# A change to a kernel

A Trainium2 kernel in raw Bass. Each change is traced through the code before it is run; then its result is given, and at the end why.

## The inputs

From the reference program:

~~~python
D_MODEL = 1024
BATCH = 1
SEQ = 128
DEPTH = 1
DEC_BATCH = 1
DEC_SEQ = 512
PAST_LEN = 128
GRID_W = 64
EPS = 1e-6
HY_CH = 512
HY_SHORT = 3
HY_EMB = 33
HY_FILT_HID = 64
HY_MIN_DECAY = math.log(1e-2) / 1.5
HY_MAX_DECAY = math.log(1e-2) / 0.3
GLA_HEADS = 4
GLA_DK = 64
GLA_DV = 128
GLA_KEY = GLA_HEADS * GLA_DK
GLA_VAL = GLA_HEADS * GLA_DV
GLA_RANK = 16
GLA_GATE_NORM = 16.0
GLA_CHUNK = 64
MIX_W = HY_CH + GLA_VAL
IN_COLS = 3 * HY_CH + 2 * GLA_KEY + 2 * GLA_VAL + 2 * GLA_RANK
PEER_HEADS = 8
PEER_NKEYS = 128
PEER_EXPERTS = PEER_NKEYS * PEER_NKEYS
PEER_DQ = 256
PEER_TOPK = 16
PEER_BLOCK = 128
kernel_name = "hyena_gla_peer_diffusion_step"
~~~

The reference program's inputs, by name, type and shape:

~~~text
x_prompt: float32 [1, 128, 1024]
x_sample: float32 [1, 512, 1024]
state_gla: float32 [1, 1, 2, 4, 64, 128]
c: float32 [1, 1024]
c_ctx: float32 [1024]
w_ada: float32 [1, 1024, 6144]
b_ada: float32 [1, 6144]
norm_pre1: float32 [1, 1024]
norm_post1: float32 [1, 1024]
norm_pre2: float32 [1, 1024]
norm_post2: float32 [1, 1024]
w_in: float32 [1, 1024, 3104]
hy_conv_w: float32 [1, 3, 1536]
hy_conv_b: float32 [1, 1536]
hf_w1: float32 [1, 33, 64]
hf_b1: float32 [1, 64]
hf_w2: float32 [1, 64, 64]
hf_b2: float32 [1, 64]
hf_w3: float32 [1, 64, 1024]
hf_freq: float32 [1, 64]
hy_bias: float32 [1, 512]
gla_w2_f: float32 [1, 16, 256]
gla_b_f: float32 [1, 256]
gla_w2_b: float32 [1, 16, 256]
gla_b_b: float32 [1, 256]
gla_norm: float32 [1, 128]
w_out: float32 [1, 1024, 1024]
peer_wq: float32 [1, 1024, 2048]
peer_keys: float32 [1, 8, 2, 128, 128]
peer_u: float32 [1, 16384, 1024]
peer_v: float32 [1, 16384, 1024]
~~~

## The kernel

This version passes the check below. Parts that the changes do not touch are left out, as marked.

~~~python
import math
from contextlib import ExitStack
import numpy as np
import concourse.bass as bass
from concourse import mybir
ALU = mybir.AluOpType
ACT = mybir.ActivationFunctionType
AX_X = mybir.AxisListType.X
F32 = mybir.dt.float32
F32R = mybir.dt.float32r
U32 = mybir.dt.uint32
BF16 = mybir.dt.bfloat16
P = 128
D = 1024
KD = D // P
LP, LS = 128, 512
T = LP + LS
TH = T // 2
NT = T // P
HY = 512
CT = HY // P
SHORT = 3
ROW = 64
EMB, HID = 33, 64
DK, DV, HEADS = 64, 128, 4
RANK = 16
LRB = 32
LRM = LRB + RANK
GATE_NORM = 16.0
EPS = 1e-6
W_V, W_OG, W_QK, W_LR = 2048, 2560, 1536, 3072
PH, NKEYS, TOPK = 8, 128, 16
HP = 2 * PH
HK = PH * TOPK
NBLK = 128
KiB = 1024
NEG = -3.0e38
C_BADA = 0
# ... lines 39 to 42 left out
C_CW = C_POST2 + KD
C_CB = C_CW + SHORT * 3 * CT
C_HB = C_CB + 3 * CT
C_GB = C_HB + CT
C_ALL = C_GB + 4
NADA = 12
ADA_1, ADA_2 = 4, 10
BLK_A = 48
QUADS = [3, 3, 2] * 4
RING = 8
GRP = 4
POOL_QUADS = [sum(QUADS[:b + 1]) - 1 for b in range(len(QUADS))]
MIX_ORDER = [("mix", 0), ("mix", 1), ("mix", 2), ("turn", 0), ("mix", 3), ("turn", 1), ("mix", 4), ("turn", 2),
             ("turn", 3), ("ada", 10), ("turn", 4), ("ada", 11)]
EO = ("Ec", "Oc", "Es", "Os")
FT = LS // 2 // P
KD_1 = 2
KV_ORDER = [(0, "f"), (0, "b"), (1, "f"), (4, "b"), (2, "f"), (3, "b"), (3, "f"), (2, "b")]
def seq_of(tile):
    return 0 if tile == 0 else 1
def bass_hybrid_layer(nc, x, cvec, w_ada, w_in, w_out, w_q, cols, hfcols, hf_w1, hf_w2, hf_w3,
                      gla_w2, gnorm, state, keys_t, u_t, v_tab, zfeat, decay, tab_fwd, tab_inv, tab_p,
                      masks, ident_d, iota_d, out, out_state):
    a_dram = nc.dram_tensor("gelu_scratch", [NBLK, P, T], F32, kind="Internal").ap()
    g_dram = nc.dram_tensor("gate_scratch", [NBLK, P, T], F32, kind="Internal").ap()
    ctx = ExitStack()
    with ctx:
        base = 17 * KiB
        def at(name, kib, shape, dt=F32):
            return nc.alloc_sbuf_tensor_at(name, shape, dt, offset=int(base + kib * KiB))
        def sem(name):
            return ctx.enter_context(nc.semaphore(name))
# ... lines 75 to 106 left out
        la = at("la", 138, [P, 4, T])
        bc = at("bc", 128, [P, 4, T])
        eq = at("eq", 158, [P, 4, T])
        ek = at("ek", 168, [P, 4, T])
        keT = at("keT", 178, [P, NT, 4, 128])
        am = at("am", 138, [P, 2, 2, 512])
        s_cur = at("s_cur", 188, [P, 2, 2, 128])
        spd = at("spd", 20, [P, 2, 4, 2, 2, 128])
        o_sb = at("o_sb", 148, [P, NT, 512])
        osq = at("osq", 146, [P, HEADS, DV])
        lr_sb = at("lr_sb", 178, [LRM, T])
        mix_sb = at("mix_sb", 148, [P, NT, D])
        diag = at("diag", 168, [P, 2, 512])
        sq_scr = at("sq_scr", 172, [P, D])
        h2T = at("h2T", 128, [P, KD, T])
        scores = at("scores", 148, [P, NT, HP, NKEYS])
        keysT = at("keysT", 188, [P, HP, NKEYS])
        qbuf = at("qbuf", 28, [P, 2, T])
        qwhi = at("qwhi", 128, [P, 2, KD, 128], F32R)
        qwlo = at("qwlo", 136, [P, 2, KD, 128], F32R)
        srep = at("srep", 128, [P, NKEYS])
        crep = at("crep", 128.5, [P, 256])
        cand = at("cand", 129.5, [P, PH, 16, 16])
        oneh = at("oneh", 137.5, [P, HK, 16])
        cols_hk = at("cols_hk", 28, [P, 4, T])
        uraw = at("uraw", 80, [P, 4, KD, 128])
        uhi = at("uhi", 96, [P, 2, KD, 128], F32R)
        ulo = at("ulo", 104, [P, 2, KD, 128], F32R)
        aout = at("aout", 112, [P, 4, T])
        eB = at("eB", 122, [P, RING, 128], BF16)
        eA = at("eA", 124, [P, 3, RING, 128], BF16)
        g3col = at("g3col", 130, [P, T])
        iota_b = at("iota_b", 132.5, [P, 128], BF16)
        part = at("part", 133, [P, 2, 128], BF16)
        rest = at("rest", 133.5, [P, 128])
        eBp = at("eBp", 134, [P, 2, 4, 128], BF16)
        jcur = at("jcur", 138, [P, 128])
        gst = at("gst", 139, [P, 2, 128, 64])
        gin = at("gin", 28, [P, 4, T])
        yacc = at("yacc", 38, [P, NT, D])
        whi = [at("whi0", 122, [P, GRP, T], F32R), at("whi1", 58, [P, GRP, T], F32R)]
        wlo = [at("wlo0", 132, [P, GRP, T], F32R), at("wlo1", 68, [P, GRP, T], F32R)]
        vhi = [at("vhi0", 142, [P, GRP, D], F32R), at("vhi1", 78, [P, GRP, D], F32R)]
        vlo = [at("vlo0", 158, [P, GRP, D], F32R), at("vlo1", 94, [P, GRP, D], F32R)]
        vraw = at("vraw", 174, [P, 4, D])
        ain = at("ain", 190, [P, 4, T])
        place = [203 * KiB]
        def small(name, shape, dt=F32):
            n = int(np.prod(shape[1:])) * 4
            t = nc.alloc_sbuf_tensor_at(name, shape, dt, offset=base + place[0])
            place[0] += (n + 31) // 32 * 32
            return t
        ident = small("ident", [P, 128])
        iota = small("iota", [P, 128])
        colv = small("colv", [P, C_ALL])
        mod = small("mod", [P, 6 * KD, 2])
        scale1 = small("scale1", [P, KD, 2])
        scale2 = small("scale2", [P, KD, 2])
        gcol = small("gcol", [P, 2, KD, 2])
        cs = small("cs", [P, KD, 2])
        cin = small("cin", [P, KD, 2])
        stat = small("stat", [P, 4, 24])
        er = small("er", [P, 4, NT])
        ones_m = small("ones_m", [P, 128])
        assert base + place[0] <= 229344, place
        w_lr = at("w_lr", 70, [P, KD, LRM])
        tabp = at("tabp", 199, [P, 4, 128])
        hbend = at("hbend", 201, [P, 4, NT])
        mask = at("mask", 201.25, [P, 2, 128])
        hfc = at("hfc", 202.25, [HID, 3])
        fw1 = at("fw1", 197, [EMB, HID])
        fw2 = at("fw2", 197.5, [HID, HID])
        modrow = at("modrow", 36, [2, 2, 512])
        zf = at("zf", 60, [EMB, T])
        ft = at("ft", 64, [HID, 2, T])
        gw2 = at("gw2", 183, [LRM, 256])
        gnrow = at("gnrow", 202.5, [P, 128])
        st_out = at("st_out", 36, [P, 2, 2, 128])
        sval = at("sval", 28 + 10.5, [P, HP, 16])
        sidx = at("sidx", 128 - 1, [P, HP, 16], U32)
        selw = at("selw", 188, [P, NT, 3, HK])
        work = at("work", 198, [P, 6, HK])
        itopf = at("itopf", 201, [P, HP, 16])
        ps = ctx.enter_context(nc.psum_tensor("ps", [P, 8, 512], F32))
        order = ["fa_p", "fa_s", "ada0", "fb_p", "fb_s", "ada1", "adc0", "ada2"]
        order += [f"fc{t}{d}" for t in range(NT) for d in "fb"]
        order += ["adc1", "ada3", "adc2", "adc3"]
        def spectra(name, f0, f1):
            return [f"{name}{f}{d}" for f in range(f0, f1) for d in (EO if f else "cs")]
        order += spectra("kd", 0, KD_1)
        order += ["tr1_p0", "tr1_p1"] + [f"tr1_{k}" for k in range(KD)]
        order += spectra("kd", KD_1, 1 + FT)
        order += [f"hy{c}{s}" for c in range(3 * CT) for s in "ps"]
        order += [f"v{t}" for t in range(NT)]
        order += [f"zt{t}" for t in range(NT)]
        order += spectra("zd", 0, 1 + FT)
        order += ["lrp", "lrs"]
        order += [f"qk{c}{s}" for c in (0, 1) for s in "ps"]
        order += [f"yi{c}{s}" for c in range(CT) for s in "ps"]
        order += [f"qk{c}{s}" for c in (2, 3) for s in "ps"]
        order += [f"la{j}{s}" for j in range(4) for s in "ps"]
        for i in range(ADA_1, ADA_2):
            order += [f"ada{i}"] + ([f"adc{i - 1}"] if i > ADA_1 else [])
        order += [f"adc{ADA_2 - 1}"]
        order += [f"og{t}" for t in range(NT)]
        order += [f"kT{c}" for c in range(NT)]
        order += [f"kv{c}{d}" for c, d in KV_ORDER]
        for c in range(NT):
            order += [f"at{c}0", f"at{c}1"] + ([f"o{c - 1}"] if c else [])
        order += [f"o{NT - 1}"]
        order += [f"gr0{s}{h}" for s in range(2) for h in range(2)]
        order += ["ot0", "mx00"] + [f"ot{c}" for c in range(1, NT)] + ["mx10"]
        for kind, t in MIX_ORDER[1:]:
            order += {"mix": [f"mx0{t}", f"mx1{t}"], "turn": [f"tr2_{t}0", f"tr2_{t}1"], "ada": [f"ada{t}"]}[kind]
        order += ["adc10", "adc11"]
        for h in range(HP):
            order += [f"q{h}p", f"q{h}s"]
            if h == 0:
                order += [f"gr1{s}{h_}" for s in range(2) for h_ in range(2)]
            else:
                order += [f"sc{h-1}p", f"sc{h-1}s"]
        order += [f"sc{HP-1}p", f"sc{HP-1}s"]
        unit = {u: n for n, u in enumerate(order)}
        assert len(unit) == len(order)
        bank_full = sem("bank_full")
        drained = [sem(f"drained{b}") for b in range(8)]
        def bank(u, a=0, b=512):
            return ps[:, unit[u] % 8, a:b]
        def wait_bank_free(eng, u):
            if unit[u] >= 8:
                eng.wait_ge(drained[unit[u] % 8], unit[u] // 8)
        def wait_unit(eng, u):
            eng.wait_ge(bank_full, unit[u] + 1)
        def drain_of(u):
            return drained[unit[u] % 8]
        def wait_drained(eng, u):
            eng.wait_ge(drained[unit[u] % 8], unit[u] // 8 + 1)
        ld_small = sem("ld_small")
        ld_filt = sem("ld_filt")
        ld_dec = sem("ld_dec")
        ld_x = sem("ld_x")
        ld_tab = sem("ld_tab")
        ld_lr = sem("ld_lr")
        ld_gw = sem("ld_gw")
        ld_state = sem("ld_state")
        ld_xr = sem("ld_xr")
        ld_keys = sem("ld_keys")
        w_landed = [sem(f"w_landed{i}") for i in range(3)]
        const_ready = sem("const_ready")
        w_lr_clear = sem("w_lr_clear")
        cs_ready = sem("cs_ready")
        modrow_ready = sem("modrow_ready")
        f_arg = sem("f_arg")
        f_sin = sem("f_sin")
        kpm_ready = sem("kpm_ready")
        kcs_ready = sem("kcs_ready")
        ssq1 = sem("ssq1")
        ms1 = sem("ms1")
        rt1 = sem("rt1")
        xn_ready = sem("xn_ready")
        z_ready = sem("z_ready")
        hyc1 = sem("hyc1")
        y_ready = sem("y_ready")
        hy_done = sem("hy_done")
        ax_ready = sem("ax_ready")
        ln_done = sem("ln_done")
        hb_ready = sem("hb_ready")
        bc_ready = sem("bc_ready")
        er_ready = sem("er_ready")
        exp_done = sem("exp_done")
        qe_ready = sem("qe_ready")
        am_ready = sem("am_ready")
        am_used = sem("am_used")
        sp_ready = sem("sp_ready")
        spd_zero = sem("spd_zero")
        st_out_ready = sem("st_out_ready")
        o_ssq = sem("o_ssq")
        o_ms = sem("o_ms")
        o_rt = sem("o_rt")
        o_ready = sem("o_ready")
        gate_ready = sem("gate_ready")
        diag_ready = sem("diag_ready")
        mix_ssq = sem("mix_ssq")
        mix_ms = sem("mix_ms")
        mix_rt = sem("mix_rt")
        x1_ready = sem("x1_ready")
        x1_ssq = sem("x1_ssq")
        x1_ms = sem("x1_ms")
        x1_rt = sem("x1_rt")
        xn2_ready = sem("xn2_ready")
        h2_ready = sem("h2_ready")
        h2hi_ready = sem("h2hi_ready")
        h2lo_ready = sem("h2lo_ready")
        qwhi_ready = sem("qwhi_ready")
        qwlo_ready = sem("qwlo_ready")
        st_done = sem("st_done")
        seq_dve = sem("seq_dve")
        seq_act = sem("seq_act")
        loads = []
        loads += [("ada", i) for i in range(ADA_1)] + [("in", 0), ("in", 512), ("in", 1024), ("in", W_V), ("in", W_QK)]
        loads += [("ada", i) for i in range(ADA_1, ADA_2)] + [("in", W_OG), ("out", 0), ("out", 512)]
        loads += [("ada", i) for i in range(ADA_2, NADA)]
        loads += [("q", 512 * i) for i in range(4)]
        wslot = {l: n for n, l in enumerate(loads)}
        def last_unit(l):
            kind, i = l
            if kind == "ada":
                return f"ada{i}"
            if kind == "out":
                return f"mx{i // 512}{NT - 1}"
            if kind == "q":
                return f"q{i // P + 3}s"
            return {0: "hy3s", 512: "hy7s", 1024: "hy11s", W_V: f"v{NT - 1}", W_OG: f"og{NT - 1}", W_QK: "qk3s"}[i]
        def wtile(l):
            return wring[:, wslot[l] % 3]
        def wait_w(eng, l):
            eng.wait_ge(w_landed[wslot[l] % 3], 16 * (wslot[l] // 3 + 1))
        scols = slice(LP, T)
        def seq_cols(s):
            return (0, LP) if s == "p" else (LP, T)
        g_stored = [sem(f"g_stored{b}") for b in range(2)]
        a_stored = [sem(f"a_stored{b}") for b in range(4)]
# ... lines 329 to 360 left out
        NB_BODY_A, NB_BODY_B = 4, len(QUADS)
        IT_A, IT_B = BLK_A // NB_BODY_A, T // P
        BLK_C = BLK_A + IT_B * NB_BODY_B
        BLK_G = NBLK - 2 * GRP
        BLK_L = BLK_C + 7
# ... lines 366 to 368 left out
        def loop(eng, n, body, *more):
            body(0, True, *more)
            with eng.Fori(1, n) as it:
                body(it, False, *more)
        def y_bank(uu):
            return (4 + uu % 5) % 8
        block = ctx.enter_context(nc.Block())
        @block.sync
        def _(sp_):
            def small_load(dst, src, s):
                sp_.dma_start(dst, src).then_inc(s, 16)
# ... lines 380 to 387 left out
            def load_w(l):
                kind, i = l
                n = wslot[l]
                if n >= 3:
                    wait_unit(sp_, last_unit(loads[n - 3]))
                src, c0 = {"ada": (w_ada, 512 * i), "in": (w_in, i), "out": (w_out, i), "q": (w_q, i)}[kind]
                sp_.dma_start(wtile(l), src.rearrange("(k p) n -> p k n", p=P)[:, :, c0:c0 + 512]
                              ).then_inc(w_landed[n % 3], 16)
# ... lines 396 to 427 left out
            def load_u(n, slot):
                sp_.dma_start(uraw[:, slot], u_t[bass.ds(n, 1)].rearrange("o p k e -> p (o k) e")
                              ).then_inc(u_landed[slot], 16)
            def store_a(n, slot):
                sp_.wait_ge(gelu_done, n + 1)
                sp_.dma_start(a_dram[bass.ds(n, 1)].rearrange("o p t -> p (o t)"), aout[:, slot]
                              ).then_inc(a_stored[slot], 16)
# ... lines 435 to 437 left out
            def step_a(it, first, b0, nb, last):
                for b in range(nb):
                    n = it * nb + b + b0
                    store_a(n, b % 4)
                    if not last:
                        sp_.wait_ge(uhi_ready, n + 1)
                        sp_.wait_ge(ulo_ready, n + 1)
                        load_u(n + 4, b % 4)
            loop(sp_, IT_A, lambda it, first: step_a(it, first, 0, NB_BODY_A, False))
            HALF = NB_BODY_B // 2
            def store_g(c, half, part_):
                ii = slice(64 * part_, 64 * part_ + 64)
                sp_.dma_start(g_dram.rearrange("i p (c t) -> c p i t", t=64)[bass.ds(c, 1)]
                              .rearrange("o p i t -> (o p) i t")[:, ii], gst[:, half, ii]).then_inc(g_stored[half], 16)
# ... lines 452 to 506 left out
        def _(pe):
            def rows(t):
                return slice(t * P, (t + 1) * P)
            def transposes(u, pieces):
                wait_bank_free(pe, u)
                for j, a in enumerate(pieces):
                    last = pe.transpose(bank(u, j * P, (j + 1) * P), a, ident[:])
                last.then_inc(bank_full, 1)
            def both(up, us, m, pieces, wait=None):
                wait_bank_free(pe, up)
                wait_bank_free(pe, us)
                n = len(pieces)
                for j, (w, ap, as_) in enumerate(pieces):
                    p_ = pe.matmul(bank(up, 0, LP)[0:m], w, ap, start=(j == 0), stop=(j == n - 1))
                    s_ = pe.matmul(bank(us)[0:m], w, as_, start=(j == 0), stop=(j == n - 1))
                    if j == n - 1:
                        p_.then_inc(bank_full, 1)
                s_.then_inc(bank_full, 1)
            def ada(i):
                u = f"ada{i}"
                wait_w(pe, ("ada", i))
                wait_bank_free(pe, u)
                for k in range(KD):
                    last = pe.matmul(bank(u)[0:2], cs[:, k, :], wtile(("ada", i))[:, k, :], start=(k == 0), stop=(k == KD - 1))
                last.then_inc(bank_full, 1)
            def ada_cols(i):
                u = f"adc{i}"
                pe.wait_ge(modrow_ready, i + 1)
                wait_bank_free(pe, u)
                for c in range(4):
                    last = pe.transpose(bank(u, 2 * c, 2 * c + 2), modrow[:, i % 2, c * P:(c + 1) * P], ident[0:2, 0:2])
                last.then_inc(bank_full, 1)
# ... lines 539 to 584 left out
            for k in range(KD):
                wait_drained(pe, f"tr1_{k}")
            for c in range(3 * CT):
                l = ("in", 512 * (c // 4))
                if c % 4 == 0:
                    wait_w(pe, l)
                both(f"hy{c}p", f"hy{c}s", P,
                     [(wtile(l)[:, k, (c % 4) * P:(c % 4 + 1) * P], hT[:, k, 0:LP], hT[:, k, LP:T]) for k in range(KD)])
            def by_token(name, l):
                wait_w(pe, l)
                for t in range(NT):
                    u = f"{name}{t}"
                    wait_bank_free(pe, u)
                    for k in range(KD):
                        last = pe.matmul(bank(u), hT[:, k, rows(t)], wtile(l)[:, k, :], start=(k == 0), stop=(k == KD - 1))
                    last.then_inc(bank_full, 1)
            by_token("v", ("in", W_V))
            pe.wait_ge(z_ready, CT)
            for t in range(NT):
                n0 = LP + (t - 1) % 2 * 2 * P + (t - 1) // 2
                pos = slice(n0, n0 + 2 * P - 1, 2) if t else rows(0)
                transposes(f"zt{t}", [z[:, c, pos] for c in range(CT)])
            for t in range(NT):
                wait_drained(pe, f"zt{t}")
            spectrum("zd", lambda t: zt[:, t], lambda t: zt[:, t], 0, 1 + FT)
            pe.wait_ge(ld_lr, 16 * 5)
            both("lrp", "lrs", LRM, [(w_lr[:, k, :], hT[:, k, 0:LP], hT[:, k, LP:T]) for k in range(KD)])
            def q_and_k(c):
                both(f"qk{c}p", f"qk{c}s", P,
                     [(wtile(("in", W_QK))[:, k, c * P:(c + 1) * P], hT[:, k, 0:LP], hT[:, k, LP:T]) for k in range(KD)])
            wait_w(pe, ("in", W_QK))
            for c in (0, 1):
                q_and_k(c)
            pe.wait_ge(y_ready, 1 + FT)
            for c in range(CT):
                cc = slice(c * P, (c + 1) * P)
                up, us = f"yi{c}p", f"yi{c}s"
                wait_bank_free(pe, up)
                pe.matmul(bank(up, 0, LP), Yc[:, 0, cc], tabp[:, 2], start=True, stop=False)
                pe.matmul(bank(up, 0, LP), Yn[:, 0, cc], tabp[:, 3], start=False, stop=True).then_inc(bank_full, 1)
                wait_bank_free(pe, us)
                for o in range(2):
                    half = bank(us, o * (LS // 2), (o + 1) * (LS // 2))
                    for f in range(FT):
                        pe.matmul(half, Yc[:, 1 + FT * o + f, cc], tabi[:, f, 0, o], start=(f == 0), stop=False)
                        last = pe.matmul(half, Yn[:, 1 + FT * o + f, cc], tabi[:, f, 1, o], start=False, stop=(f == FT - 1))
                last.then_inc(bank_full, 1)
            for c in (2, 3):
                q_and_k(c)
            pe.wait_ge(ld_gw, 32)
            for u in ("lrp", "lrs"):
                wait_drained(pe, u)
            for j in range(4):
                r = slice(LRB * (j // 2), LRB * (j // 2) + RANK)
                both(f"la{j}p", f"la{j}s", P, [(gw2[r, (j % 2) * P:(j % 2 + 1) * P], lr_sb[r, 0:LP], lr_sb[r, LP:T])])
            for i in range(ADA_1, ADA_2):
                ada(i)
                if i > ADA_1:
                    ada_cols(i - 1)
            ada_cols(ADA_2 - 1)
            by_token("og", ("in", W_OG))
            pe.wait_ge(qe_ready, 1)
            for c in range(NT):
                transposes(f"kT{c}", [ek[:, j, rows(c)] for j in range(4)])
            for c in range(NT):
                wait_drained(pe, f"kT{c}")
            for t in range(NT):
                wait_drained(pe, f"v{t}")
            for c, d in KV_ORDER:
                u = f"kv{c}{d}"
                wait_bank_free(pe, u)
                for kt in range(2):
                    last = pe.matmul(bank(u, kt * 256, kt * 256 + 256), keT[:, c, "fb".index(d) * 2 + kt, :],
                                     v_sb[:, c, kt * 256:kt * 256 + 256], start=True, stop=True)
                last.then_inc(bank_full, 1)
            def chunk_out(c):
                u = f"o{c}"
                pe.wait_ge(am_ready, c + 1)
                if c == 0:
                    pe.wait_ge(sp_ready, 1)
                wait_bank_free(pe, u)
                for kt in range(2):
                    pair = bank(u, 256 * kt, 256 * kt + 256)
                    if c:
                        for j in range(2):
                            pe.matmul(pair, eq[:, 2 * j + kt, rows(c)], spd[:, j, c - 1, kt].rearrange("p x e -> p (x e)"),
                                      start=(j == 0), stop=False, skip_group_check=True)
                    for h in (2 * kt, 2 * kt + 1):
                        hc = slice(h * P, (h + 1) * P)
                        last = pe.matmul(bank(u, h * P, (h + 1) * P), am[:, c % 2, 0, hc], v_sb[:, c, hc],
                                         start=(c == 0), stop=True, skip_group_check=True)
                last.then_inc(bank_full, 1)
            for c in range(NT):
                for x in range(2):
                    u = f"at{c}{x}"
                    r = slice(64 * x, 64 * x + 64)
                    wait_bank_free(pe, u)
                    for q in range(4):
                        last = pe.matmul(bank(u, q * P, (q + 1) * P), ek[r, q, rows(c)], eq[r, q, rows(c)],
                                         start=True, stop=True)
                    last.then_inc(bank_full, 1)
                if c:
                    chunk_out(c - 1)
            chunk_out(NT - 1)
            def gate_rows(g):
                for n in range(4):
                    u = f"gr{g}{n // 2}{n % 2}"
                    pe.wait_ge(diag_ready, 4 * g + n + 1)
                    wait_bank_free(pe, u)
                    pe.matmul(bank(u), ones_m[:], diag[:, n % 2], start=True, stop=True).then_inc(bank_full, 1)
            gate_rows(0)
            def heads_turned(c):
                pe.wait_ge(o_ready, c + 1)
                transposes(f"ot{c}", [o_sb[:, c, h * P:(h + 1) * P] for h in range(HEADS)])
            def mix(t, h):
                u = f"mx{h}{t}"
                wait_drained(pe, f"ot{t}")
                wait_bank_free(pe, u)
                for k in range(KD):
                    last = pe.matmul(bank(u), mixT[:, k, rows(t)], wtile(("out", 512 * h))[:, k, :],
                                     start=(k == 0), stop=(k == KD - 1))
                last.then_inc(bank_full, 1)
            pe.wait_ge(hy_done, 2 * CT)
            for h in range(2):
                wait_w(pe, ("out", 512 * h))
            heads_turned(0)
            mix(0, 0)
            for c in range(1, NT):
                heads_turned(c)
            mix(0, 1)
            for kind, t in MIX_ORDER[1:]:
                if kind == "mix":
                    for h in range(2):
                        mix(t, h)
                elif kind == "ada":
                    ada(t)
                else:
                    pe.wait_ge(xn2_ready, t + 1)
                    for h in range(2):
                        transposes(f"tr2_{t}{h}", [mix_sb[:, t, (4 * h + j) * P:(4 * h + j + 1) * P] for j in range(4)])
            for i in range(ADA_2, NADA):
                ada_cols(i)
            pe.wait_ge(ld_keys, 16)
            def key_scores(h):
                wait_drained(pe, f"q{h}p")
                wait_drained(pe, f"q{h}s")
                wait_bank_free(pe, f"sc{h}p")
                pe.matmul(bank(f"sc{h}p", 0, NKEYS), qbuf[:, h % 2, 0:LP], keysT[:, h, :], start=True, stop=True
                          ).then_inc(bank_full, 1)
                wait_bank_free(pe, f"sc{h}s")
                for t in range(1, NT):
                    last = pe.matmul(bank(f"sc{h}s", (t - 1) * NKEYS, t * NKEYS), qbuf[:, h % 2, rows(t)],
                                     keysT[:, h, :], start=True, stop=True)
                last.then_inc(bank_full, 1)
            def three_parts(ua, ub, whi_, wlo_):
                wait_bank_free(pe, ua)
                wait_bank_free(pe, ub)
                for k in range(KD):
                    for j, (w, h) in enumerate(((whi_, h2hi), (whi_, h2lo), (wlo_, h2hi))):
                        st, en = k == 0 and j == 0, k == KD - 1 and j == 2
                        first = pe.matmul(bank(ua, 0, TH), w[:, k, :], h[:, k, 0:TH], start=st, stop=en)
                        last = pe.matmul(bank(ub, 0, TH), w[:, k, :], h[:, k, TH:T], start=st, stop=en)
                first.then_inc(bank_full, 1)
                last.then_inc(bank_full, 1)
            pe.wait_ge(h2lo_ready, NT)
            for h in range(HP):
                pe.wait_ge(qwhi_ready, h + 1)
                pe.wait_ge(qwlo_ready, h + 1)
                three_parts(f"q{h}p", f"q{h}s", qwhi[:, h % 2], qwlo[:, h % 2])
                if h == 0:
                    gate_rows(1)
                else:
                    key_scores(h - 1)
            key_scores(HP - 1)
            for b in range(8):
                pe.wait_ge(drained[b], len([u for u in order if unit[u] % 8 == b]))
            def first_products(n, b, first, beside=None):
                pe.wait_ge(uhi_ready, n + 1)
                pe.wait_ge(ulo_ready, n + 1)
                if not (first and b < 2):
                    pe.wait_ge(gelu_done, n - 1)
                hb = 2 * (b % 2)
                for k in range(KD):
                    parts = ((uhi, h2hi), (uhi, h2lo), (ulo, h2hi))
                    for j, (w, h) in enumerate(parts):
                        st, en = k == 0 and j == 0, k == KD - 1 and j == 2
                        for a in range(2):
                            last = pe.matmul(ps[:, hb + a, 0:TH], w[:, b % 2, k, :], h[:, k, a * TH:(a + 1) * TH], start=st, stop=en)
                    if k == KD - 1:
                        last.then_inc(h_full, 1)
                    if beside:
                        beside(k)
            def step_a(it, first):
                for b in range(NB_BODY_A):
                    first_products(it * NB_BODY_A + b, b, first)
            def slots_to_rows(t):
                if t >= NT:
                    return
                pe.wait_ge(sel_ready, t + 1)
                if t >= 2:
                    pe.wait_ge(cl_drained, t - 1)
                for j in range(3):
                    last = pe.transpose(ps[:, 6 + t % 2, j * P:(j + 1) * P], selw[:, t, j, :], ident[:])
                last.then_inc(cl_full, 1)
            loop(pe, IT_A - 1, step_a)
            for n in range(BLK_A - 4, BLK_A):
                first_products(n, n % 4, False, slots_to_rows if n == BLK_A - 1 else None)
            def step_b(it, first):
                for b in range(NB_BODY_B):
                    q0, nq = 4 * sum(QUADS[:b]), 4 * QUADS[b]
                    def gate_matrices(k):
                        for q in range(q0 + nq * k // KD, q0 + nq * (k + 1) // KD):
                            tok = it * P + q
                            quad = q // 4
                            if q % 4 == 0 and not (first and quad < 4):
                                pe.wait_ge(gate_staged, it * 32 + quad - 3)
                            pe.wait_ge(onehot_ready, tok + 1)
                            if quad in POOL_QUADS:
                                pe.wait_ge(onehot_j_ready, (it * len(POOL_QUADS) + POOL_QUADS.index(quad)) * 4 + q % 4 + 1)
                            o_ = ps[:, 4 + quad % 4, (q % 4) * P:(q % 4 + 1) * P]
                            row = eBp[:, b % 2, q % 4] if quad in POOL_QUADS else eB[:, q % RING]
                            for j in range(3):
                                last = pe.matmul(o_, row, eA[:, j, q % RING], start=(j == 0), stop=(j == 2))
                            last.then_inc(onehot_used, 1)
                    first_products(it * NB_BODY_B + b + BLK_A, b, False, gate_matrices)
            loop(pe, IT_B, step_b)
            with pe.Fori(0, (NBLK - BLK_C) // 4) as it:
                for b in range(4):
                    first_products(it * 4 + b + BLK_C, b, False)
            pe.wait_ge(gate_staged, T // 4)
            def step_2(it, first):
                for g in range(2):
                    pe.wait_ge(whi_ready, it * 2 * GRP + (g + 1) * GRP)
                    pe.wait_ge(wlo_ready, it * 2 * GRP + (g + 1) * GRP)
                    pe.wait_ge(vhi_ready, it * 2 * GRP + (g + 1) * GRP)
                    pe.wait_ge(vlo_ready, it * 2 * GRP + (g + 1) * GRP)
                    for u in range(2 * NT):
                        t, h = u // 2, u % 2
                        uu = g * 2 * NT + u
                        if not (first and uu < 5):
# ... lines 825 to 833 left out
        PI = 3.1415925
        MAGIC = 12582912.0
# ... lines 836 to 838 left out
            def seq(ins):
                chain[0] += 1
                ins.then_inc(seq_dve, 1)
                dve.wait_ge(seq_dve, chain[0])
            def rsqrt_mean(row, n, width, ms, rt, parts=1):
                v = stat[:, row, 0:n]
                if parts == 2:
                    seq(dve.tensor_tensor(v, v, stat[:, row, n:2 * n], ALU.add))
                dve.tensor_scalar(v, v, 1.0 / width, EPS, ALU.mult, ALU.add).then_inc(ms, 1)
                dve.wait_ge(rt, 1)
                seq(dve.reciprocal(v, v))
# ... lines 850 to 865 left out
            def modulation(i):
                u = f"adc{i}"
                wait_unit(dve, u)
                seq_pair = bank(u, 0, 8).rearrange("p (c s) -> p c s", s=2)
                dve.tensor_tensor(mod[:, 4 * i:4 * i + 4, :], seq_pair,
                                  colv[:, C_BADA + 4 * i:C_BADA + 4 * i + 4].unsqueeze(2).broadcast_to([P, 4, 2]),
                                  ALU.add).then_inc(drain_of(u), 1)
                wait_drained(dve, u)
# ... lines 874 to 893 left out
            def modulated(dst, c, g):
                seq(dve.scalar_tensor_tensor(dst[:], mod[:, c:c + KD, :], 1.0,
                                             colv[:, g:g + KD].unsqueeze(2).broadcast_to([P, KD, 2]), ALU.add, ALU.mult))
# ... lines 897 to 1033 left out
            def er_of(r, j, c):
                return er[r, 2 * j:2 * j + 2, c].unsqueeze(2).broadcast_to([r.stop - r.start, 2, P])
            dve.wait_ge(spd_zero, 1)
            def before_chunk(j, c):
                for h in range(2):
                    r = slice(64 * h, 64 * h + 64)
                    last = dve.tensor_tensor(spd[r, j, c - 1, :, h], s_cur[r, j], er_of(r, j, c), ALU.mult)
                return last
# ... lines 1042 to 1101 left out
            def wait_gate_rows(g):
                for n in range(4):
                    wait_drained(dve, f"gr{g}{n // 2}{n % 2}")
# ... lines 1105 to 1107 left out
            def rsqrt_of(v, ms, rt, n):
                dve.tensor_scalar(v, v, 1.0 / D, EPS, ALU.mult, ALU.add).then_inc(ms, 1)
                dve.wait_ge(rt, n)
                seq(dve.reciprocal(v, v))
            def mixed(t):
                dve.wait_ge(mix_ssq, t + 1)
                v = stat[:, 2, t:t + 1]
                seq(dve.tensor_tensor(v, stat[:, 2, 8 + 2 * t:9 + 2 * t], stat[:, 2, 9 + 2 * t:10 + 2 * t], ALU.add))
                rsqrt_of(v, mix_ms, mix_rt, t + 1)
                seq(dve.scalar_tensor_tensor(mix_sb[:, t], mix_sb[:, t], v, g1row[:, seq_of(t)], ALU.mult, ALU.mult))
                dve.tensor_tensor(x_sb[:, t], x_sb[:, t], mix_sb[:, t], ALU.add).then_inc(x1_ready, 1)
                dve.wait_ge(x1_ssq, t + 1)
                v = stat[:, 3, t:t + 1]
                rsqrt_of(v, x1_ms, x1_rt, t + 1)
                dve.tensor_scalar(mix_sb[:, t], x_sb[:, t], v, None, ALU.mult).then_inc(xn2_ready, 1)
            def turned(t):
                s = seq_of(t)
                for h in range(2):
                    u = f"tr2_{t}{h}"
                    wait_unit(dve, u)
                    for j in range(4):
                        k = 4 * h + j
                        last = dve.tensor_scalar(h2T[:, k, t * P:(t + 1) * P], bank(u, j * P, (j + 1) * P), scale2[:, k, s:s + 1],
                                                 mod[:, 3 * KD + k, s:s + 1], ALU.mult, ALU.add)
                    last.then_inc(drain_of(u), 1)
# ... lines 1133 to 1225 left out
            def split_weights(it, b, first):
                n = it * 2 * GRP + b
                s = b % 4
                dve.wait_ge(a_landed[s], it * 32 + 16 * (b // 4 + 1))
                dve.wait_ge(g_landed[s], it * 32 + 16 * (b // 4 + 1))
                dve.tensor_tensor(ain[:, s], ain[:, s], gin[:, s], ALU.mult).then_inc(w_ready, 1)
                dve.wait_ge(whi_ready, n + 1)
                dve.tensor_tensor(wlo[b // GRP][:, b % GRP], ain[:, s], whi[b // GRP][:, b % GRP].bitcast(F32),
                                  ALU.subtract).then_inc(wlo_ready, 1)
# ... lines 1235 to 1248 left out
            def finish(t):
                dve.wait_ge(y_ssq, t + 1)
                v = stat[:, 0, t:t + 1]
                rsqrt_of(v, y_ms, y_rt, t + 1)
                seq(dve.scalar_tensor_tensor(yacc[:, t], yacc[:, t], v, g2row[:, seq_of(t)], ALU.mult, ALU.mult))
                dve.tensor_tensor(yacc[:, t], yacc[:, t], x_sb[:, t], ALU.add).then_inc(y_fin, 1)
            for b in range(GRP):
                split_weights(0, b, True)
            dve.wait_ge(h_full, NBLK)
            def step_2(it, first, last):
                for b in range(GRP, 2 * GRP):
                    split_weights(it, b, first)
                add_up(it, 0, first=first)
                if not last:
                    for b in range(GRP):
                        split_weights(it + 1, b, False)
                add_up(it, 1, last)
            step_2(0, True, False)
            with dve.Fori(1, IT_2 - 1) as it:
                step_2(it, False, False)
            step_2(IT_2 - 1, False, True)
        @block.scalar
        def _(act):
            chain = [0]
            def seq(ins):
                chain[0] += 1
                ins.then_inc(seq_act, 1)
                act.wait_ge(seq_act, chain[0])
            def move(u, dst, src=None, func=ACT.Copy, **kw):
                wait_unit(act, u)
                act.activation(dst, bank(u) if src is None else src, func, **kw).then_inc(drain_of(u), 1)
            def mod_row(i):
                if i >= 2:
                    wait_unit(act, f"adc{i - 2}")
                move(f"ada{i}", modrow[:, i % 2], bank(f"ada{i}")[0:2])
                wait_drained(act, f"ada{i}")
                act.sem_inc(modrow_ready, 1)
            act.wait_ge(ld_small, 16 * 3)
            act.activation(cs[:], cin[:], ACT.Silu).then_inc(cs_ready, 1)
            for layer in range(2):
                act.wait_ge(f_arg, layer + 1)
                act.activation(fh[:, layer], ft[:, 0], ACT.Sin).then_inc(f_sin, 1)
                mod_row(layer)
            mod_row(2)
            act.wait_ge(ld_x, 16)
            for t in range(NT):
                if t:
                    act.wait_ge(ssq1, t)
                act.activation(Kscr[:], x_sb[:, t], ACT.Square,
                               accum_out=stat[:, 0, t:t + 1]).then_inc(ssq1, 1)
            act.wait_ge(ms1, 1)
            act.activation(stat[:, 0, 0:NT], stat[:, 0, 0:NT], ACT.Sqrt).then_inc(rt1, 1)
            for i in range(3, ADA_1):
                mod_row(i)
            for j, d in enumerate("cs"):
                move(f"kd0{d}", Kcs[:, 0, j])
            for f in range(1, 1 + FT):
                for j, d in enumerate(EO):
                    move(f"kd{f}{d}", kraw[:, f - 1, j])
            for c in range(3 * CT):
                dst = (x0, x1, z)[c // CT]
                if c == CT:
                    act.wait_ge(kcs_ready, FT)
                for s in "ps":
                    u = f"hy{c}{s}"
                    c0, c1 = seq_cols(s)
                    wait_unit(act, u)
                    act.activation(dst[:, c % CT, c0:c1], bank(u, 0, c1 - c0), ACT.Identity,
                                   bias=colv[:, C_CB + c:C_CB + c + 1],
                                   scale=colv[:, C_CW + 3 * CT + c:C_CW + 3 * CT + c + 1]).then_inc(hyc1, 1)
            for t in range(NT):
                move(f"v{t}", v_sb[:, t])
            for t in range(NT):
                move(f"zt{t}", zt[:, t])
            for f in range(1, 1 + FT):
                for j, d in enumerate("cs"):
                    move(f"zd{f}E{d}", eraw[:, f - 1, j])
            act.wait_ge(y_ready, 1 + FT)
            for s in "ps":
                c0, c1 = seq_cols(s)
                u = f"lr{s}"
                move(u, lr_sb[:, c0:c1], bank(u, 0, c1 - c0)[0:LRM])
            for c in range(4):
                for s in "ps":
                    c0, c1 = seq_cols(s)
                    u = f"qk{c}{s}"
                    move(u, qk[:, c, c0:c1], bank(u, 0, c1 - c0), scale=DK ** -0.5 if c < 2 else 1.0)
            act.wait_ge(hy_done, 2 * CT)
            act.wait_ge(ax_ready, 1)
            seq(act.activation(eq[:], eq[:], ACT.Exp, scale=-1.0))
            act.activation(eq[:], eq[:], ACT.Ln, bias=1.0).then_inc(ln_done, 1)
            for i in range(4, 7):
                mod_row(i)
            act.wait_ge(hb_ready, 1)
            act.activation(er[:], hbend[:], ACT.Exp, scale=1 / GATE_NORM).then_inc(er_ready, 1)
            act.wait_ge(bc_ready, 1)
            act.activation(ek[:], bc[:], ACT.Exp, scale=-1 / GATE_NORM)
            act.activation(eq[:], bc[:], ACT.Exp, scale=1 / GATE_NORM).then_inc(exp_done, 1)
            for i in range(7, ADA_2):
                mod_row(i)
            for t in range(NT):
                move(f"og{t}", og_sb[:, t], func=ACT.Silu)
            for c in range(NT):
                move(f"kT{c}", keT[:, c].rearrange("p j n -> p (j n)"))
            for c in range(NT):
                wait_unit(act, f"o{c}")
                for h in range(HEADS):
                    act.activation(osq[:, h], bank(f"o{c}", h * DV, (h + 1) * DV), ACT.Square,
                                   accum_out=stat[:, 1, 4 * c + h:4 * c + h + 1]).then_inc(o_ssq, 1)
                    act.wait_ge(o_ssq, 4 * c + h + 1)
                move(f"o{c}", o_sb[:, c])
            act.wait_ge(o_ms, 1)
            act.activation(stat[:, 1, 0:NT * HEADS], stat[:, 1, 0:NT * HEADS], ACT.Sqrt).then_inc(o_rt, 1)
            def gate_rows(g):
                for n in range(4):
                    s, h = n // 2, n % 2
                    move(f"gr{g}{s}{h}", (g1row, g2row)[g][:, s, h * 512:(h + 1) * 512])
            gate_rows(0)
            for c in range(NT):
                move(f"ot{c}", mixT[:, CT:KD, c * P:(c + 1) * P], bank(f"ot{c}").rearrange("p (h t) -> p h t", t=P))
            def mixed(t):
                for h in range(2):
                    u = f"mx{h}{t}"
                    wait_unit(act, u)
                    seq(act.activation(sq_scr[:, 0:512], bank(u), ACT.Square, accum_out=stat[:, 2, 8 + 2 * t + h:9 + 2 * t + h]))
                    act.activation(mix_sb[:, t, h * 512:(h + 1) * 512], bank(u), ACT.Copy).then_inc(drain_of(u), 1)
                    wait_drained(act, u)
                act.sem_inc(mix_ssq, 1)
                act.wait_ge(mix_ms, t + 1)
                act.activation(stat[:, 2, t:t + 1], stat[:, 2, t:t + 1], ACT.Sqrt).then_inc(mix_rt, 1)
                act.wait_ge(x1_ready, t + 1)
                act.activation(sq_scr[:], x_sb[:, t], ACT.Square, accum_out=stat[:, 3, t:t + 1]).then_inc(x1_ssq, 1)
                act.wait_ge(x1_ms, t + 1)
                act.activation(stat[:, 3, t:t + 1], stat[:, 3, t:t + 1], ACT.Sqrt).then_inc(x1_rt, 1)
            def turned(t):
                for h in range(2):
                    wait_drained(act, f"tr2_{t}{h}")
                act.activation(h2hi[:, :, t * P:(t + 1) * P], h2T[:, :, t * P:(t + 1) * P], ACT.Copy).then_inc(h2hi_ready, 1)
            for kind, t in MIX_ORDER:
                if kind == "ada":
                    if t == ADA_2:
                        act.wait_ge(stored, 16)
                    mod_row(t)
                else:
                    (mixed if kind == "mix" else turned)(t)
            def split_q(h):
                l = ("q", 512 * (h // 4))
                if h % 4 == 0:
                    wait_w(act, l)
                if h >= 2:
                    wait_unit(act, f"q{h - 2}s")
                act.activation(qwhi[:, h % 2], wtile(l)[:, :, (h % 4) * P:(h % 4 + 1) * P], ACT.Copy).then_inc(qwhi_ready, 1)
            act.wait_ge(h2lo_ready, NT)
            split_q(0)
            for h in range(HP):
                if h + 1 < HP:
                    split_q(h + 1)
                if h >= 2:
                    wait_unit(act, f"sc{h - 2}s")
                for a, s in enumerate("ps"):
                    u = f"q{h}{s}"
                    move(u, qbuf[:, h % 2, a * TH:(a + 1) * TH], bank(u, 0, TH))
                if h == 0:
                    gate_rows(1)
            def split_u(n, b, first):
                act.wait_ge(u_landed[b % 4], n_round(n, b))
                if not (first and b < 2):
                    act.wait_ge(h_full, n - 1)
                    act.wait_ge(ulo_ready, n - 1)
                act.activation(uhi[:, b % 2], uraw[:, b % 4], ACT.Copy).then_inc(uhi_ready, 1)
            def n_round(n, b):
                return (n - b % 4) * 4 + 16
            def gelu(n, b, first):
                act.wait_ge(h_full, n + 1)
                if not first:
                    act.wait_ge(a_stored[b % 4], (n - b % 4) * 4)
                hb = 2 * (b % 2)
                act.activation(aout[:, b % 4].rearrange("p (a t) -> p a t", a=2), ps[:, hb:hb + 2, 0:TH],
                               ACT.Gelu_apprx_tanh).then_inc(gelu_done, 1)
            split_u(0, 0, True)
            def pair(n, b, first, first_split):
                split_u(n + 1, b + 1, first_split)
                gelu(n, b, first)
            def stage(it, b, first):
                for quad in range(sum(QUADS[:b]), sum(QUADS[:b + 1])):
                    act.wait_ge(onehot_used, it * 128 + 4 * (quad + 1))
                    half, off = quad // 16, (quad % 16) * 4
                    if quad % 16 == 0 and not first:
                        act.wait_ge(g_stored[half], it * 32)
                    act.activation(gst[:, half, :, off:off + 4], ps[:, 4 + quad % 4, :].rearrange("p (q i) -> p i q", q=4),
                                   ACT.Copy).then_inc(gate_staged, 1)
            for b in range(NB_BODY_A):
                pair(b, b, True, b == 0)
            with act.Fori(1, IT_A - 1) as it:
                for b in range(NB_BODY_A):
                    pair(it * NB_BODY_A + b, b, False, False)
            for n in range(BLK_A - 4, BLK_A):
                if n == BLK_A - 2:
                    act.wait_ge(topk_exp_in, 1)
                    act.activation(selw[:, :, 2], selw[:, :, 2], ACT.Exp).then_inc(topk_exp, 1)
                pair(n, n % 4, False, False)
            def step_b(it, first):
                for b in range(NB_BODY_B):
                    n = it * NB_BODY_B + b + BLK_A
                    split_u(n + 1, b + 1, False)
                    stage(it, b, first)
                    gelu(n, b, False)
            loop(act, IT_B, step_b)
            def high_parts(it, b, first):
                n = it * 2 * GRP + b
                g, s = b // GRP, b % 4
                if not first:
                    act.wait_ge(y_full, it * 4 * NT - 2 * NT * (2 - g) + 2 * NT)
                act.wait_ge(v_landed[s], it * 32 + 16 * (b // 4 + 1))
                act.activation(vhi[g][:, b % GRP], vraw[:, s], ACT.Copy).then_inc(vhi_ready, 1)
                act.wait_ge(w_ready, n + 1)
                act.activation(whi[g][:, b % GRP], ain[:, s], ACT.Copy).then_inc(whi_ready, 1)
            for n in range(BLK_C, NBLK):
                if n + 1 < NBLK:
                    split_u(n + 1, (n + 1) % 4, False)
                gelu(n, n % 4, False)
                if BLK_G <= n < BLK_G + GRP:
                    high_parts(0, n - BLK_G, True)
            for b in range(GRP, 2 * GRP):
                high_parts(0, b, True)
            with act.Fori(1, IT_2) as it:
                for b in range(2 * GRP):
                    high_parts(it, b, False)
            act.wait_ge(vlo_ready, NBLK)
            for t in range(NT):
                act.wait_ge(y_added, IT_2 * 4 * NT - 2 * NT + 2 * (t + 1))
# ... lines 1480 to 1512 left out
            def split_u(n, b, first):
                pool.wait_ge(uhi_ready, n + 1)
                if not (first and b < 2):
                    pool.wait_ge(h_full, n - 1)
                pool.tensor_tensor(ulo[:, b % 2], uraw[:, b % 4], uhi[:, b % 2].bitcast(F32), ALU.subtract).then_inc(ulo_ready, 1)
            def step_u(it, first):
                for b in range(4):
                    split_u(it * 4 + b, b, first)
            loop(pool, BLK_A // 4, step_u)
            split_u(BLK_A, 0, False)
            def step_b(it, first):
                for b in range(NB_BODY_B):
                    if b == 0:
                        pool.wait_ge(jcur_ready, it + 1)
                    if not (first and b < 2):
                        pool.wait_ge(onehot_used, it * P + 4 * (sum(QUADS[:b - 1]) if b else -QUADS[-1]))
                    split_u(it * NB_BODY_B + b + BLK_A + 1, (b + 1) % 4, False)
                    for q in range(4):
                        col = 4 * POOL_QUADS[b] + q
                        pool.tensor_scalar(eBp[:, b % 2, q], iota_b[:], jcur[:, col:col + 1], None, ALU.is_equal
                                           ).then_inc(onehot_j_ready, 1)
# ... lines 1534 to 1536 left out
            def split_v(it, b):
                g = b // GRP
                pool.wait_ge(vhi_ready, it * 2 * GRP + b + 1)
                pool.tensor_tensor(vlo[g][:, b % GRP], vraw[:, b % 4], vhi[g][:, b % GRP].bitcast(F32), ALU.subtract
                                   ).then_inc(vlo_ready, 1)
# ... lines 1542 to 1552 left out
def shape_constants():
# ... lines 1554 to 1568 left out
    def tables(L):
        ang = np.pi * np.outer(np.arange(L), 2 * np.arange(L) + 1) / (2 * L)
        return np.cos(ang), np.sin(ang)
    C, S = tables(LS)
# ... lines 1573 to 1577 left out
    C, S = tables(LP)
# ... lines 1579 to 1584 left out
def kernel(**inputs):
# ... lines 1586 to 1588 left out
    def columns(v):
        return v.reshape(-1, P).T
# ... lines 1591 to 1611 left out
    for name, v in data.items():
        arrays[f"in_{name}"] = np.ascontiguousarray(v)
        args.append(nc.dram_tensor(f"in_{name}", v.shape, F32, kind="ExternalInput").ap())
    outs = [("out_x", [T, D]), ("out_state", [1, 1, 2, HEADS, DK, DV])]
    for name, shape in outs:
        args.append(nc.dram_tensor(name, shape, F32, kind="ExternalOutput").ap())
# ... lines 1618 to 1621 left out
def build(nc, args):
    args[-1] = args[-1].rearrange("b l q h d e -> (b l) q h d e")
    bass_hybrid_layer(nc, *args)
~~~

## The check

Each version is built for the chip and then run in the instruction-level simulator with its race detector on. The run must end, and the outputs must be finite and agree with the reference within bounds. A version can fail by a data race, a semaphore race, a deadlock, NaN or inf, wrong values, a read of memory that it has not written, or a refusal by the build. The simulator fills memory that was never written with NaN and refuses most reads of bytes that still belong to an earlier tile. The race detector takes semaphore waits and drains, with what follows from them, as order. Queue order serves between TensorE's matmuls and transposes, except in the row-tile case below; on another engine it does not order a compute instruction's write after an earlier compute instruction's read, whatever the distance. It also counts as data races, when nothing orders them, two engines on one PSUM bank and 32-partition quadrant, reads included; two matmuls from different row tiles of one tiling mode into one bank and quadrant; and two Pool instructions in which different Q7 cores both read or both write the same 16 partitions, the cores being counted from each operand's start partition. A wait on an engine's compute instruction covers its earlier compute instructions. Most reads of SBUF or PSUM bytes last written under another tensor's name are refused, padding included.

## Change 1, to the kernel above

~~~diff
--- before.py
+++ after.py
@@ -214,8 +214,8 @@
         for c in range(NT):
             order += [f"at{c}0", f"at{c}1"] + ([f"o{c - 1}"] if c else [])
         order += [f"o{NT - 1}"]
-        order += [f"gr0{s}{h}" for s in range(2) for h in range(2)]
-        order += ["ot0", "mx00"] + [f"ot{c}" for c in range(1, NT)] + ["mx10"]
+        order += ["ot0", "mx00"] + [f"ot{c}" for c in range(1, NT)]
+        order += [f"gr0{s}{h}" for s in range(2) for h in range(2)] + ["mx10"]
         for kind, t in MIX_ORDER[1:]:
             order += {"mix": [f"mx0{t}", f"mx1{t}"], "turn": [f"tr2_{t}0", f"tr2_{t}1"], "ada": [f"ada{t}"]}[kind]
         order += ["adc10", "adc11"]
@@ -692,7 +692,6 @@
                     pe.wait_ge(diag_ready, 4 * g + n + 1)
                     wait_bank_free(pe, u)
                     pe.matmul(bank(u), ones_m[:], diag[:, n % 2], start=True, stop=True).then_inc(bank_full, 1)
-            gate_rows(0)
             def heads_turned(c):
                 pe.wait_ge(o_ready, c + 1)
                 transposes(f"ot{c}", [o_sb[:, c, h * P:(h + 1) * P] for h in range(HEADS)])
@@ -711,6 +710,7 @@
             mix(0, 0)
             for c in range(1, NT):
                 heads_turned(c)
+            gate_rows(0)
             mix(0, 1)
             for kind, t in MIX_ORDER[1:]:
                 if kind == "mix":
@@ -1363,9 +1363,9 @@
                 for n in range(4):
                     s, h = n // 2, n % 2
                     move(f"gr{g}{s}{h}", (g1row, g2row)[g][:, s, h * 512:(h + 1) * 512])
-            gate_rows(0)
             for c in range(NT):
                 move(f"ot{c}", mixT[:, CT:KD, c * P:(c + 1) * P], bank(f"ot{c}").rearrange("p (h t) -> p h t", t=P))
+            gate_rows(0)
             def mixed(t):
                 for h in range(2):
                     u = f"mx{h}{t}"
~~~

### Trace

1. The diff, hunk by hunk.
   - `order`: the four `gr0` units move from before `ot0` to after `ot4`, ahead of `mx10`. Unit numbers, and so banks (`unit % 8`) and drain counts, change for `ot0`, `mx00`, `ot1`–`ot4` and `gr0*`.
   - PE: `gate_rows(0)` is removed before `heads_turned`; it read `diag`, `ones_m` and waited `diag_ready`.
   - PE: `gate_rows(0)` is added between the `heads_turned(1..4)` loop and `mix(0, 1)`.
   - ACT: `gate_rows(0)`, which writes `g1row`, moves from before the `ot` moves to after them, still ahead of `mixed`.

2. Does the PE still fill units in list order? `wait_unit` needs `bank_full >= unit + 1`, so order matters. PE now issues `heads_turned(0)`, `mix(0, 0)`, `heads_turned(1..4)`, `gate_rows(0)`, `mix(0, 1)`. With `u = f"mx{h}{t}"` these are ot0, mx00, ot1–ot4, gr000, gr001, gr010, gr011, mx10. The list reads the same, and each unit gives one `bank_full` increment. That matches.

3. Unit numbers, counted from the list. The first line gives 8; `fc` brings 18; the next four 22; `kd` for f 0 and 1 brings 28; `tr1` 38; `kd` for f 2 42; `hy` 66; `v` 71; `zt` 76; `zd` 86; `lr` 88; `qk` 92; `yi` 100; `qk` 104; `la` 112; `ada`/`adc` 4 to 9 bring 124; `og` 129; `kT` 134; `kv` 142; `at`/`o` 156; `o4` 157.
   Before, gr0 held 157–160, ot0 161, mx00 162, ot1–ot4 163–166, mx10 167.
   After, ot0 is 157 (bank 5), mx00 158 (bank 6), ot1–ot4 159–162 (banks 7, 0, 1, 2), gr000 163 (bank 3), gr001 164 (bank 4), gr010 165 (bank 5), gr011 166 (bank 6), mx10 167 (bank 7). Units from 167 on keep their numbers.

4. Are the banks free for the units up to gr010? The wait is `eng.wait_ge(drained[unit[u] % 8], unit[u] // 8)`. For gr010, unit 165, it asks `drained[5] >= 20`; units 5, 13, ..., 157 are twenty, the last being ot0. ACT drains ot0 in its `move(f"ot{c}", ...)` loop, which now stands before `gate_rows(0)`. That wait can be met.

5. Who frees bank 6 for gr011? Unit 166 asks `drained[6] >= 20`. Units 6, 14, ..., 158 are twenty, and the twentieth is mx00. Its only printed drain is ACT `mixed(0)`: `act.activation(mix_sb[:, t, h * 512:(h + 1) * 512], bank(u), ACT.Copy).then_inc(drain_of(u), 1)`. No printed line of another engine increments it.

6. When does ACT reach `mixed(0)`? After the `ot` moves it runs `gate_rows(0)`, whose last trip is `move("gr011", ...)`. `move` opens with `wait_unit(act, u)`, meaning `bank_full >= 167`. The increment to 167 comes from the gr011 matmul itself, the 167th unit. PE sits before that matmul at `wait_bank_free(pe, u)` with `drained[6]` at 19. PE waits for ACT's drain of mx00; ACT, in program order, waits for PE's gr011 before that drain. The cycle is closed, independent of timing.

7. Could the passing order have had the same cycle? There gr011 was unit 160, bank 0, preceded by unit 152, which is `o3` in the list (at40 153, at41 154, o3 155 corrects this: 152 is `o2`). `o2` is drained by `move(f"o{c}", o_sb[:, c])` before `gate_rows(0)`. mx00 at 162 shared bank 2 with 170, well after `mixed(0)` could begin. So the cycle is new.

8. Does `diag` stay intact until the later read? It spans 168–172 KiB; `mix_sb` ends at 168, `sq_scr` begins at 172. The DVE lines that fill `diag` (gate_diagonals) are left out; if they stand before `o_ready` on that queue, a third and fourth diagonal might stall even earlier, which would be the same kind of stop. This is not decided by printed lines.

9. Does any earlier race follow from the moved waits? The `ot` moves still follow `o_ready` through PE's transposes and `bank_full`. `mixT`'s and `g1row`'s placement is left out, so whether the earlier `mixT` write loses an order cannot be settled. `o_sb` at 148 is reused by `mix_sb` only in `mixed(0)`, after the `ot` transposes.

10. Weighing: the mutual wait of step 6 holds on every schedule: PE stops at `drained[6] >= 20`, ACT at `bank_full >= 167`, and DVE's `wait_gate_rows(0)` can never finish. Steps 8 and 9 give only possibilities. The forecast is a deadlock.

Verdict before the run: it deadlocks (chance of passing: 2 in 100).

### Result

The version deadlocked.

~~~text
DeadlockException: Deadlock detected!
simulate(): machine quiescent with 18 timeline(s) still parked — deadlock:
  Core 0: ACT waits for PE, PE waits for ACT.
  The program has branches, so an instruction said to be still to come may never run.
  Core 0: ACT is stuck at I-14542 (Activation, kernel.py:1279): bank_full (Sem100) is 166 and must be >= 167. PE I-1955 (Matmult, kernel.py
~~~

## Trying a fix

Step 6 found it. ACT's `bank_full` stop at 166, needing 167, is `gr011`'s `wait_unit`; the cut message's PE Matmult fits `gr011` awaiting `mx00`. The distance of eight units must shrink: placing `ot1` before `mx00` gives seven and keeps the moved gate rows.

~~~diff
--- before.py
+++ after.py
@@ -215,5 +215,5 @@
             order += [f"at{c}0", f"at{c}1"] + ([f"o{c - 1}"] if c else [])
         order += [f"o{NT - 1}"]
-        order += ["ot0", "mx00"] + [f"ot{c}" for c in range(1, NT)]
+        order += ["ot0", "ot1", "mx00"] + [f"ot{c}" for c in range(2, NT)]
         order += [f"gr0{s}{h}" for s in range(2) for h in range(2)] + ["mx10"]
         for kind, t in MIX_ORDER[1:]:
@@ -708,6 +708,7 @@
                 wait_w(pe, ("out", 512 * h))
             heads_turned(0)
+            heads_turned(1)
             mix(0, 0)
-            for c in range(1, NT):
+            for c in range(2, NT):
                 heads_turned(c)
             gate_rows(0)
~~~

`ot1` becomes 158 and `mx00` 159, so `gr011` at 166 waits only for `ot1`, which ACT drains before `gate_rows(0)`. `mx10` at 167 now waits for `mx00`, but `mixed(0)` drains that before waiting for `mx10`. List and PE order agree, and later units keep their numbers. The remaining risk is in left-out DVE order or placements behind the old stop; a pass is likely. Chance of passing: 90 in 100.

The patched version passed the check.

The pass bears out the cycle and the patch, which cures it; the patched version was not run on a chip. The gate rows keep their new place. Given up: `mx00` now follows `ot1`'s `o_ready`, and `mx10` waits for `mx00`'s drain.

False in the try: "waits only for `ot1`"; `gr011` also waits for `diag_ready`. "Must shrink" is too strong: ACT draining `mx00` before `gate_rows(0)` would also break the cycle.

## Why change 1 failed

The rule comes from `wait_bank_free(pe, u)`: the unit eight places earlier must be drained by an instruction that its engine can reach without waiting, directly or through another engine, for the new unit or a later one. Before the change, `gr011` followed `o2` in its bank, and ACT drained `o2` ahead of `gate_rows(0)`.

A chip would hang too (not run): the same waits are semaphore waits, and the Trainium skill's page on hangs names unsatisfiable semaphore waits as a cause.

The trace in hindsight. Steps 5 and 6 decided it, and the run agreed.

False: step 9, "only in `mixed(0)`". `o_sb` covers 148 to 158 KiB and each `mix_sb` tile 4 KiB, so `mixed(0)`, `mixed(1)` and `mixed(2)` all overlap it. Step 7 first says unit 152 is "`o3`"; it is `o2`, as the step itself corrects. Step 1 says that the drain counts change for every moved unit; `unit // 8` stays 20 for `ot2`, `ot3`, `ot4` and `gr011`, and only their banks change.

Steps 8 and 9 rested partly on left-out lines. In the failing run `gr010` was filled, so the third diagonal did not stall; with PE waiting for ACT, the fourth likely did not either. The patched version's pass settles both doubts for that version, as far as the check goes.

To carry over. When units that rotate over eight banks are reordered, find each unit whose predecessor eight places earlier has changed; it may be a unit that kept its own number, as `mx10` did. Check that the predecessor's drain can be reached without a wait, in the draining engine's program or through another engine, for that unit or a later one.
